# A change to a kernel

A Trainium2 kernel in raw Bass. Each change is traced through the code before it is run; then its result is given, and at the end why.

## The inputs

From the reference program:

~~~python
D_MODEL = 1024
BATCH = 1
SEQ = 512
DEPTH = 2
D_FF = 2816
MLSTM_HEADS = 4
MLSTM_HEAD_DIM = 64
MLSTM_WIDTH = MLSTM_HEADS * MLSTM_HEAD_DIM
MLSTM_CHUNK = 64
SSM_HEADS = 8
SSM_HEAD_DIM = 64
SSM_WIDTH = SSM_HEADS * SSM_HEAD_DIM
SSM_STATE = 128
SSM_GROUPS = 2
SSM_CONV = 4
SSM_CONV_DIM = SSM_WIDTH + 2 * SSM_GROUPS * SSM_STATE
SSM_CHUNK = 128
DIFF_HEADS = 4
DIFF_QK_DIM = 32
DIFF_V_DIM = 64
DIFF_WIDTH = DIFF_HEADS * DIFF_V_DIM
Q_BLOCK = 128
REL_BUCKETS = 32
REL_MAX_DIST = 128
D_MIX = MLSTM_WIDTH + SSM_WIDTH + DIFF_WIDTH
IN_SPLIT_SIZES = (MLSTM_WIDTH, MLSTM_WIDTH, MLSTM_WIDTH, MLSTM_WIDTH, MLSTM_HEADS, MLSTM_HEADS,
                  SSM_WIDTH, SSM_CONV_DIM, SSM_HEADS,
                  2 * DIFF_HEADS * DIFF_QK_DIM, 2 * DIFF_HEADS * DIFF_QK_DIM, DIFF_WIDTH)
D_IN = sum(IN_SPLIT_SIZES)
NORM_EPS = 1e-6
DEPTH_2 = 1
GRID_W = 64
CTX_LEN = 256
MIX_WIDTH = D_MODEL
DN_WIDTH = MIX_WIDTH // 2
DN_HEADS = 4
DN_HEAD_DIM = DN_WIDTH // DN_HEADS
def setup_inputs(seed=0):
    out = dict(first_inputs(seed))
    for name, value in second_inputs(seed + 1).items():
        if name != "x":
            out[name + "_2"] = value
    return out
def setup_inputs(seed=0):
    import zlib
    import numpy as np
    out = dict(_drawn_inputs(seed))
    spreads = {}
    factors = {'ssm_conv_b': 5.277,
     'ctx_2': 6.973,
     'c_ctx_2': 8.0,
     'b_mod_2': 8.0,
     'norm1_2': 8.0,
     'norm2_2': 8.0,
     'a_log_2': 3.73,
     'dn_norm_2': 8.0,
     'pool_scale_2': 4.297,
     'norm_f_2': 2.827}
    for name, (base, spread) in spreads.items():
        noise = np.random.default_rng([zlib.crc32(name.encode()), seed]).standard_normal(out[name].shape)
        drawn = base * np.exp(spread * noise) if base else spread * noise
        out[name] = __import__('jax').numpy.asarray(drawn.astype(out[name].dtype))
    for name, factor in factors.items():
        out[name] = (out[name] * factor).astype(out[name].dtype)
    return out
~~~

## The kernel

This version passes the check below. Parts that the changes do not touch are left out, as marked.

~~~python
import math
import numpy as np
import concourse.bass as bass
import concourse.mybir as mybir
from concourse.alu_op_type import AluOpType as ALU
F32 = mybir.dt.float32
FR = mybir.dt.float32r
U32 = mybir.dt.uint32
ACT = mybir.ActivationFunctionType
AX = mybir.AxisListType.X
T = 512
D = 1024
# ... lines 13 to 20 left out
SLOT = 2048
CONSTS = ["ident", "one", "b32", "GE", "GT", "LE", "LT", "NEGU", "I2"]
def const_arrays():
# ... lines 24 to 39 left out
    for g, w in enumerate((2, 4, 8, 16)):
# ... lines 41 to 47 left out
        cnt = ((hr - lr)[:, None] * (hc - lc)[None, :]).astype(np.float64).reshape(512)
        box[g] = (np.kron(R, C) - np.diag(cnt)).T
        inv[g] = 1.0 / cnt
    box = box.reshape(4, 4, 128, 512).transpose(0, 2, 1, 3).reshape(4, 128, 2048)
    return k, oh, neg.astype(np.float32), np.ascontiguousarray(box), np.tile(inv.reshape(1, 2048), (128, 1)).astype(np.float32)
COLS = [(f"{n}{l}", w) for l in range(2) for n, w in
        (("n1_", 8), ("nm_", 8), ("n2_", 8), ("cw_", 32), ("cb_", 8), ("qw_", 1), ("kw_", 1), ("yw_", 8))] + [
    ("norm1", 8), ("norm2", 8), ("cw2", 48), ("psc", 4), ("bmod", 48), ("normf", 8)]
ROWS = [(f"{n}{l}", w) for l in range(2) for n, w in
        (("gb_", 64), ("al_", 32), ("D_", 8), ("lam_", 128))] + [
    ("al2", 8), ("dtb2", 8), ("dn", 128)]
def offsets(spec):
    out, at = {}, 0
    for n, w in spec:
        out[n] = (at, w)
        at += w
    return out, at
class Count:
    def __init__(self, nc, name, k):
        self.sem, self.n, self.value, self.k = nc.alloc_semaphore(name), 0, {}, k
    def tick(self, key, by=1):
        self.n += by
        assert self.value.setdefault(key, self.n) == self.n, key
        return self.sem, by
    def at(self, key):
        return self.sem, (self.value.get(key, 1) if self.k.counting else self.value[key])
class Part:
    def __init__(self, count, name):
        self.count, self.name = count, name
    def tick(self, key, by=1):
        return self.count.tick((self.name, key), by)
    def at(self, key):
        return self.count.at((self.name, key))
class Eng:
    def __init__(self, h):
        self.h, self.seen = h, {}
    def wait_ge(self, *points):
        for sem, v in points:
            if self.seen.get(sem.name, 0) < v:
                self.seen[sem.name] = v
                self.h.wait_ge(sem, v)
class Quiet:
    def __getattr__(self, name):
        return lambda *a, **kw: self
class Ring:
    def __init__(self, k, name, slots, before=None):
        self.slots, self.count, self.released = slots, 0, {}
        self.landed = [k.count(f"{name}{i}") for i in range(len(slots))]
        self.before = before or {}
    def reserve(self, m):
        self.count += m
        return self.count - m
    def place(self, n):
        return n % len(self.slots)
    def last(self, n):
        return n - len(self.slots)
    def free(self, e, n):
        i = self.place(n)
        if n >= len(self.slots):
            for c, key in self.released.get(self.last(n), ()):
                e.wait_ge(c.at(key))
        else:
            for c, key in self.before.get(i, ()):
                e.wait_ge(c.at(key))
    def load(self, e, n, src, w=SLOT):
        i = self.place(n)
        self.free(e, n)
        e.h.dma_start(self.slots[i][:, 0:w], src).then_inc(*self.landed[i].tick(n, 16))
    def at(self, n):
        return self.landed[self.place(n)].at(n)
    def slot(self, n, w=SLOT):
        return self.slots[self.place(n)][:, 0:w]
# ... lines 120 to 126 stand in the diff
    def joined(self, k, a, b):
        a, b = self.slots[a], self.slots[b]
        at = [k.where[x[0].tensor.name] + x[0].offset for x in (a, b)]
        return len(a) == len(b) == 1 and at[0] + SLOT == at[1]
    def place(self, n):
        m = n - len(self.slots)
        return n if m < 0 else self.turns[m % len(self.turns)]
    def last(self, n):
        m = n - len(self.slots)
        return self.turns[m] if m < len(self.turns) else n - len(self.turns)
    def load(self, e, n, src):
        i, c = self.place(n), 0
        self.free(e, n)
        for part in self.slots[i]:
# ... lines 141 to 149 stand in the diff
            self.both[n + 1] = n
        else:
            self.load(e, n, src[:, 0:SLOT])
            self.load(e, n + 1, src[:, SLOT:2 * SLOT])
# ... lines 154 to 159 stand in the diff
            if a in self.wide:
                c += 4 * (n & 1)
                return self.wide[a][:, c * 512:c * 512 + 512]
        for part in self.slots[self.place(n)]:
            if c * 512 < part.shape[1]:
                return part[:, c * 512:c * 512 + 512]
            c -= part.shape[1] // 512
def mm(e, out, l, r, start=True, stop=True):
    return e.h.matmul(out, l, r, start=start, stop=stop)
def mm3(e, out, l, r, start, stop):
    mm(e, out, l[0], r[0], start, False)
    mm(e, out, l[0], r[1], False, False)
    return mm(e, out, l[1], r[0], False, stop)
def tt(e, out, a, b, op):
    return e.h.tensor_tensor(out, a, b, op)
def ts(e, out, a, s1, op0, s2=None, op1=None):
    if op1 is None:
        return e.h.tensor_scalar(out, a, s1, None, op0)
    return e.h.tensor_scalar(out, a, s1, s2, op0, op1)
def stt(e, out, a, s, b, op0, op1):
    return e.h.scalar_tensor_tensor(out, a, s, b, op0, op1)
def act(e, out, a, f, bias=0.0, scale=1.0, acc=None):
    if acc is not None:
        return e.h.activation(out, a, f, bias=bias, scale=scale, accum_out=acc)
    return e.h.activation(out, a, f, bias=bias, scale=scale)
def v3(ap, a):
    return ap.rearrange("p (a b) -> p a b", a=a)
def v4(ap, a, b):
    return ap.rearrange("p (a b c) -> p a b c", a=a, b=b)
class Space:
    def __init__(self, *regions):
        self.regions, self.used = regions, [0] * len(regions)
    def get(self, n):
        n = (n + 7) // 8 * 8
        for i, r in enumerate(self.regions):
            if self.used[i] + n <= r.shape[1]:
                self.used[i] += n
                return r[:, self.used[i] - n:self.used[i]]
        raise MemoryError(n)
class Kernel:
    def __init__(self, nc, A, out_x):
        self.nc, self.A, self.out_x, self.counting = nc, A, out_x, True
        self.counts, self.top, self.where, self.nbuf, self.unit_log = {}, 0, {}, 0, []
        self.NM = 53000 + SLOT
        self.memu = nc.alloc_sbuf_tensor_at("memu", [128, 192], U32, offset=MEM_AT + 4 * self.NM)
        self.bank = [nc.alloc_psum_tensor(f"ps{i}", [128, 512], F32) for i in range(8)]
        al = self.al
        self.ring = Ring(self, "w_landed", [al(SLOT) for _ in range(NSLOT)])
        self.kst = al(128 * len(CONSTS))
        self.K = {n: self.kst[:, i * 128:(i + 1) * 128] for i, n in enumerate(CONSTS)}
        self.CO = {n: i * 128 for i, n in enumerate(CONSTS)}
        self.sel = al(512)
        self.coff, cn = offsets(COLS)
        self.roff, rn = offsets(ROWS)
        self.cols, self.oms = al(cn), al(16)
        self.rowsf = al(max(rn, SLOT))
        self.rows = self.rowsf[:, 0:rn]
        self.MOD = v3(al(96), 48)
        self.A1, self.A2, self.Ac = al(8), al(8), al(8)
        self.ms, self.warm = al(8), al(8)
        self.sw = v3(self.fr(al(1024)), 32)
        self.swh, self.swl = self.sw[:, :, 0:16], self.sw[:, :, 16:32]
        self.xT = v3(al(4096), 8)
        self.hTf = al(4096)
        self.hT = v3(self.hTf, 8)
        self.rstd = al(512)
# ... lines 226 to 232 left out
        self.early = self.at(self.NM - SLOT, SLOT)
        self.base = self.top
        self.w_hi, self.w_lo, self.w_used = self.count("w_hi"), self.count("w_lo"), self.count("w_used")
# ... lines 236 to 240 left out
    def count(self, name):
        if name not in self.counts:
            self.counts[name] = Count(self.nc, name, self)
        return self.counts[name]
    def at(self, a, n, dt=F32):
        h = self.nc.alloc_sbuf_tensor_at(f"b{self.nbuf}", [128, n], dt, offset=MEM_AT + 4 * a)
        self.nbuf += 1
        self.where[h.name] = a
        return h[:, :]
    def al(self, n):
# ... lines 251 to 254 left out
        assert self.top <= self.NM - SLOT, (self.top, self.NM)
        return self.at(a, n)
    def reset(self, to=None):
        self.top = self.base if to is None else to
# ... lines 259 to 272 left out
class Stage:
    def __init__(self, k, kind, name):
        self.k, self.name = k, name
        self.P, self.S, self.V, self.G = (Part(k.count(f"{kind}_{n}"), name) for n in ("sums", "acts", "vecs", "pools"))
# ... lines 277 to 288 left out
    def __init__(self, kind, n, half, src, tag, nf=8):
        self.kind, self.n, self.half, self.src, self.tag, self.nf = kind, n, half, src, tag, nf
class Dense(Stage):
    after, presplit = None, False
# ... lines 293 to 296 left out
    def add(self, kind, src, w, tag, nf=8):
        n = self.k.ring.reserve(1)
# ... lines 299 to 314 left out
    def load_sp(self, e, i):
        it = self.items[i]
        if it.half == 0:
            self.k.ring.load(e, it.n, *it.src)
    def views(self, i):
        it, u = self.items[i], (self.g0 + i) % 3
        slot = self.k.ring.slot(it.n, it.src[1])
# ... lines 322 to 332 left out
    def split_act(self, e, i):
        hi, lo, src = self.views(i)
        e.wait_ge(self.k.ring.at(self.items[i].n))
# ... lines 336 to 341 left out
    def split_lo(self, e, i):
        hi, lo, src = self.views(i)
        e.wait_ge(self.S.at(("hi", i)))
        tt(e, lo, src, hi.bitcast(F32), ALU.subtract).then_inc(*self.lower(i).tick(("lo", i)))
        if self.items[i].half:
            self.k.ring.released[self.items[i].n] = [(self.lower(j), ("lo", j)) for j in (i - 1, i)]
# ... lines 348 to 353 left out
    def fm_pe(self, e, i, bank, n, src, ready, order=range(8)):
# ... lines 355 to 361 left out
    def tok_pe(self, e, i, bank, src, ready, tiles=(0, 1)):
        half = self.items[i].half
        w = [self.views(j) for j in (i - half, i - half + 1)]
        for t in [2 * half + j for j in tiles]:
            c = slice(t * 128, t * 128 + 128)
# ... lines 367 to 415 left out
    def scale_act(self, e, bank, n, dst, full=None):
# ... lines 417 to 424 left out
    def scale_dve(self, e, n, src, dst, scale_col, shift_col=None, full=None, behind=()):
# ... lines 426 to 471 left out
class Begin(Dense):
    def __init__(self, k):
        super().__init__(k, "begin", "start")
        self.items = []
        self.dma = {n: k.count(f"in_{n}") for n in ("cols", "k_const")}
        self.dx = [k.count(f"in_x{i}") for i in range(4)]
# ... lines 478 to 483 left out
        k, A, after = self.k, self.k.A, self.after
# ... lines 485 to 500 left out
        k, after = self.k, self.after
# ... lines 502 to 511 left out
class Modulation(Stage):
    def __init__(self, k, host):
# ... lines 514 to 519 left out
        self.dma = {n: k.count(f"in_{n}") for n in ("k_oh", "rel_bias", "k_neg", "smallw", "rows", "F_out", "bias", "crow")}
# ... lines 521 to 523 left out
    def after_item(self, n):
# ... lines 525 to 528 left out
        if 0 <= j < 12 and r < 4:
            if r % 2 == 0:
                self.load[2 * j + r // 2] = self.k.ring.reserve(1)
            out = out + [("mod", 4 * j + r)]
        return out
    def sp(self, e, name, i):
        k, A = self.k, self.k.A
        if name == "begin":
            for h in range(4):
                r = slice(32 * h, 32 * h + 32)
# ... lines 539 to 544 left out
        elif name == "mod" and i % 2 == 0:
            self.k.ring.load(e, self.load[i // 2], self.k.A["wmod"][i // 2])
    def pe(self, e, name, i):
        k, B = self.k, self.k.bank
        if name == "rel":
# ... lines 550 to 552 left out
            for h in range(4):
                r = slice(32 * h, 32 * h + 32)
# ... lines 555 to 570 left out
    def dve(self, e, name, i):
# ... lines 572 to 590 left out
        elif name == "mod":
            n = self.load[i // 2]
            w = k.ring.slot(n)[:, 1024 * (i % 2):1024 * (i % 2) + 1024]
            e.wait_ge(k.ring.at(n), self.V.at("silu"))
# ... lines 595 to 600 left out
            if i % 2:
                k.ring.released[n] = [(self.V, ("mod", i, 1 if i < 16 else 0))]
# ... lines 603 to 687 left out
class Delta(Stage):
    HALVES = (slice(0, 64), slice(64, 128))
    SETUP = ("soft", "beta", "decay", "cum", "first")
    NAMES = ("kk", "tr", "lev0", "lev1", "lev2", "lev3", "lev4", "lev5", "Tt", "Y", "Z", "off", "ex", "wu", "state")
    def __init__(self, k, name, nt, kT, Kt, Vt, qT, ab, O, groups, parts, al, host=None):
        super().__init__(k, "delta", name)
        self.ready, self.after = host is None, None
# ... lines 695 to 774 left out
    def cs(self, step, j):
        return slice(self.tile(step, j) * 128, self.tile(step, j) * 128 + 128)
    def half(self, j):
        return (0, 64) if j < 4 else (64, 0)
    def pe_step(self, e, name, r):
        k, P, S, V, G, K = self.k, self.P, self.S, self.V, self.G, self.k.K
        nt, n8 = self.nt, 8 * self.nt
        s, J = self.rounds[r]
        R = (slice(0, 64), slice(64, 128))
        if name == "cum":
# ... lines 785 to 789 left out
            for i in range(nt):
                for dr in range(2):
                    c = slice(8 * i + 4 * dr, 8 * i + 4 * dr + 4)
# ... lines 793 to 797 left out
        for j in J if name not in self.SETUP else ():
# ... lines 799 to 810 left out
            elif name == "kk":
                kh = self.kT[:, j % 4, self.cs(s, j)]
# ... lines 813 to 815 left out
                if self.qT is None:
                    p = mm(e, B[:, 0:128], kh, kh)
                else:
                    p = mm(e, v3(B[:, 0:256], 2), kh, self.qk[:, :, j % 4, self.cs(s, j)])
                p.then_inc(*P.tick((s, j, "kk")))
# ... lines 821 to 879 left out
    def pair_pe(self, e, lev, s, pair):
        P, S, V = self.P, self.S, self.V
        R = (slice(0, 64), slice(64, 128))
# ... lines 883 to 901 left out
    def act_step(self, e, name, r):
        k, P, S, V = self.k, self.P, self.S, self.V
# ... lines 904 to 928 left out
        for j in J if name not in self.SETUP else ():
# ... lines 930 to 934 left out
            elif name == "kk" and not self.ready:
# ... lines 936 to 965 left out
    def weights(self, e, r, j, part):
        K, s = self.k.K, self.rounds[r][0]
        if r:
            e.wait_ge(self.P.at((*self.old(r, j), "ex")))
        ts(e, self.XB[j % self.m], K["GT"] if j < 4 else K["LT"], self.sc(self.x, s, j), ALU.mult).then_inc(
            *part.tick((s, j, "XB")))
    def dve_step(self, e, name, r):
        k, P, S, V, G, K = self.k, self.P, self.S, self.V, self.G, self.k.K
# ... lines 974 to 1005 left out
        elif name == "first":
            e.wait_ge(V.at(("x", nt - 1)))
            for j in J:
                self.weights(e, 0, j, V)
        for j in J if name not in self.SETUP else ():
            q = j % self.m
            B = self.B[q]
            if name == "kk":
                e.wait_ge(P.at((s, j, "kk")), G.at((s, j, "mask")))
# ... lines 1015 to 1063 left out
        if name == "lev4" and r + 1 < len(self.rounds) and not self.ready:
            for j in self.rounds[r + 1][1]:
                self.weights(e, r + 1, j, V)
    def pool_step(self, e, name, r):
        k, S, G = self.k, self.S, self.G
        s, J = self.rounds[r]
        if name == "lev1" and r + 1 < len(self.rounds) and self.ready:
            for j in self.rounds[r + 1][1]:
                self.weights(e, r + 1, j, G)
# ... lines 1073 to 1097 left out
        elif name == "lev0" and self.ready and self.kept(s):
            for j in J:
                q, c = j % self.m, slice((j % 4) * 128, (j % 4) * 128 + 128)
# ... lines 1101 to 1107 left out
class Context(Conv):
    def __init__(self, k, host):
# ... lines 1110 to 1123 left out
        self.dma = k.count("in_ctx")
# ... lines 1125 to 1144 left out
        src, dst = (self.kT, self.Kt) if m < 2 else (self.vT, self.Vt)
# ... lines 1146 to 1151 left out
        k, P, S, V, B = self.k, self.P, self.S, self.V, self.k.bank
# ... lines 1153 to 1179 left out
        k, P, S, V, B = self.k, self.P, self.S, self.V, self.k.bank
# ... lines 1181 to 1199 left out
        k, P, S, V, B = self.k, self.P, self.S, self.V, self.k.bank
# ... lines 1201 to 1228 left out
class FFN(Dense):
    def __init__(self, k, idx, nm, guest=None):
# ... lines 1231 to 1243 left out
        for grp in range(4):
            nf = min(self.f0[grp + 1], NF) - self.f0[grp]
            for f in range(self.f0[grp], self.f0[grp] + nf, 2):
                g, u = k.ring.reserve(1), k.ring.reserve(1)
                for h in range(2):
                    self.put(Item("fm", g, h, (k.A["wg"][idx, f // 2], SLOT), ("gate", f + h)))
                    self.put(Item("fm", u, h, (k.A["wu"][idx, f // 2], SLOT), ("up", f + h)))
            for d in range(0, 8, 2):
                n = k.ring.reserve(1)
# ... lines 1253 to 1259 left out
    def put(self, item):
# ... lines 1261 to 1263 left out
        for name, j in self.guest.after_item(len(self.mine) - 1) if self.guest else ():
            if name == "item":
                if j % 2 == 0:
                    self.guest.n = self.k.ring.reserve(1)
                self.guest.at_item.append(len(self.items))
                self.items.append(Item("fm", self.guest.n, j % 2, (self.k.A["win2"][2 + j // 2], SLOT), ("item", j)))
# ... lines 1270 to 1287 left out
    def place(self, i):
        return self.mine.index(i)
    def bank(self, i):
        return self.k.bank[self.place(i) % 4]
    def read(self, i):
        tag = self.items[i].tag
        return self.V.at(tag if tag[0] == "down" else ({"gate": "g", "up": "both"}[tag[0]], tag[1]))
    def group(self, f):
        return min((f + self.shift) // 6, 3)
    def steps(self):
        yield from self.first()
        late = 3 if self.before.name == "start" else 1
        for i in range(len(self.items)):
            if i or late < 3:
                yield from self.ahead(i)
            yield "sum", i
            if i == late - 1:
                yield "norm", 0
                for j in range(late):
                    yield "read", j
            elif i >= late:
# ... lines 1309 to 1321 left out
    def pe(self, e):
        k, P, S, V = self.k, self.P, self.S, self.V
        for name, i in self.steps():
# ... lines 1325 to 1330 left out
            elif name == "sum":
# ... lines 1332 to 1336 left out
                n = self.place(i)
# ... lines 1338 to 1353 left out
    def act(self, e):
        k, P, S, V = self.k, self.P, self.S, self.V
        self.enter(e)
        for name, i in self.steps():
# ... lines 1358 to 1370 left out
            elif name == "read" and tag[0] == "up":
# ... lines 1372 to 1378 left out
                e.wait_ge(V.at(("both", f)))
# ... lines 1380 to 1388 left out
    def dve(self, e):
        k, P, S, V = self.k, self.P, self.S, self.V
        self.enter(e)
        for name, i in self.steps():
# ... lines 1393 to 1411 left out
            elif name == "read" and tag[0] == "up":
# ... lines 1413 to 1419 left out
                tt(e, t, t, self.bank(i)[:, :], ALU.mult).then_inc(*V.tick(("both", f)))
# ... lines 1421 to 1433 left out
class Mixer(Dense):
# ... lines 1435 to 1438 left out
    def __init__(self, k, l):
# ... lines 1440 to 1471 left out
        self.both = [v3(cut(2112, 260), 4), v3(cut(2624, 260), 4)]
# ... lines 1473 to 1486 left out
        for kind, name, first, n in (("fm", "xbc", 2, 4), ("fm", "qk", 0, 2), ("tok", "V1", 8, 1), ("fm", "dqk", 6, 2),
                                     ("tok", "dv", 12, 1), ("tok", "z", 10, 2), ("tok", "mo", 9, 1)):
            for i in range(n):
                self.add(kind, win[first + i], SLOT, (name, i))
        self.np = len(self.items)
        for blk in range(4):
            self.add("fm", k.A["wout"][l, blk], SLOT, ("out", blk))
# ... lines 1494 to 1597 left out
    def steps(self):
# ... lines 1599 to 1601 left out
        for i in range(self.np):
            late = self.items[i].kind == "tok" and self.items[i].half
            if not late and i not in (2, 22, 24):
                yield from self.ahead(i)
            if i > 19:
                for m in range(3):
                    yield ("third", (i, m)) if m < 2 else ("sum", i)
                    if m == 2 and late and i < 25:
# ... lines 1610 to 1621 left out
            if late:
# ... lines 1623 to 1664 left out
    def put(self, i):
# ... lines 1666 to 1669 left out
        t = slice(2 * half, 2 * half + 2)
# ... lines 1671 to 1693 left out
    def pe(self, e):
        k, P, S, V, G, K, B = self.k, self.P, self.S, self.V, self.G, self.k.K, self.k.bank
        for name, i in self.steps():
# ... lines 1697 to 1770 left out
            elif name == "mA":
                h, r0 = i, (i % 2) * 64
                qh, kh = self.qk[r0:r0 + 64, h // 2, :], self.qk[r0:r0 + 64, 2 + h // 2, :]
# ... lines 1774 to 1780 left out
                for s in range(4):
                    c = slice(s * 128, s * 128 + 128)
                    p = mm(e, B[2 + h % 2][:, c], kh[:, c], qh[:, c])
# ... lines 1784 to 1794 left out
            elif name == "mS":
                e.wait_ge(S.at(("mK", 1)), V.at("Vw"))
                for h in range(4):
                    g, r = h // 2, slice((h % 2) * 64, (h % 2) * 64 + 64)
# ... lines 1799 to 1802 left out
            elif name == "mI":
                e.wait_ge(V.at(("C", 2, 1)))
                for q in range(2):
                    r = slice(q * 64, q * 64 + 64)
# ... lines 1807 to 1811 left out
            elif name == "mB":
                h = i
                if h:
                    e.wait_ge(V.at(("both", h - 1)), V.at(("dmean", h - 1)))
# ... lines 1816 to 1849 left out
            elif name == "sA":
                h, g = i, i // 4
                if h % 4 == 0:
                    e.wait_ge(V.at(("xbc", 6 + g)), V.at(("skip", 3)) if h else S.at(("xs", 3)))
                    for s in range(4):
                        c = slice(3 + s * 128, 131 + s * 128)
# ... lines 1856 to 1860 left out
            elif name == "sB":
# ... lines 1862 to 1865 left out
                for t in range(4):
                    c = slice(t * 128, t * 128 + 128)
# ... lines 1868 to 1877 left out
            elif name == "sS":
                e.wait_ge(V.at(("X2", i)), V.at(("inter", 0, 3)) if i else S.at(("bT", 1)))
                for s in range(3):
                    p = mm(e, self.wide(s), self.BT[:, i, s * 128:s * 128 + 128], self.X2[:, s, :])
                p.then_inc(*P.tick(("sS", i)))
            elif name == "sI":
                e.wait_ge(V.at(("S", i, 3)), V.at(("xbc", 6 + i)))
                for t in range(1, 4):
                    p = mm(e, self.wide(t - 1), self.xbc[:, 6 + i, 3 + t * 128:131 + t * 128], self.St[:, t - 1, :])
# ... lines 1887 to 1900 left out
    def wide(self, s):
# ... lines 1902 to 1906 left out
    def third_pe(self, e, i, m):
# ... lines 1908 to 1912 left out
        for n in range(cut[m], cut[m + 1]):
# ... lines 1914 to 1917 left out
            at = slice((2 * half + t) * 128, (2 * half + t) * 128 + 128)
# ... lines 1919 to 1923 left out
        k, P, S, V, B = self.k, self.P, self.S, self.V, self.k.bank
# ... lines 1925 to 1957 left out
        P, S, V, B = self.P, self.S, self.V, self.k.bank
# ... lines 1959 to 1976 left out
        P, S, V, B = self.P, self.S, self.V, self.k.bank
# ... lines 1978 to 1997 left out
    def act(self, e):
        k, P, S, V, G, B = self.k, self.P, self.S, self.V, self.G, self.k.bank
        self.enter(e)
        for name, i in self.steps():
# ... lines 2002 to 2020 left out
            elif name == "sum" and i < self.np:
# ... lines 2022 to 2040 left out
                else:
# ... lines 2042 to 2045 left out
                    if it.tag[0] == "z":
                        e.wait_ge(V.at(("both", 3)))
# ... lines 2048 to 2097 left out
            elif name == "mB":
                o = self.both[i % 2]
                e.wait_ge(V.at(("both", i)))
# ... lines 2101 to 2123 left out
            elif name == "sA":
# ... lines 2125 to 2128 left out
                for s in range(4):
                    c = slice(s * 128, s * 128 + 128)
# ... lines 2131 to 2172 left out
    def dve(self, e):
        k, P, S, V, K, B, G = self.k, self.P, self.S, self.V, self.k.K, self.k.bank, self.G
        self.enter(e)
        for name, i in self.steps():
# ... lines 2177 to 2239 left out
            elif name == "mref":
# ... lines 2241 to 2249 left out
                for q in range(2):
                    r = slice(64 * q, 64 * q + 64)
# ... lines 2252 to 2273 left out
            elif name == "mB":
                h = i
                o, den = self.both[h % 2], self.den[h % 2][:, 0:4].unsqueeze(2)
# ... lines 2277 to 2279 left out
                tt(e, o, v3(B[6][:, 0:260], 4), self.mI[:, h % 2, h // 2, :, :], ALU.add).then_inc(*V.tick(("both", h)))
# ... lines 2281 to 2305 left out
            elif name == "sA":
# ... lines 2307 to 2319 left out
                for s in range(4):
                    c = slice(s * 128, s * 128 + 128)
# ... lines 2322 to 2331 left out
            elif name == "sS":
                e.wait_ge(P.at(("sS", i)), S.at("wexp"))
                e.h.tensor_copy(self.St[:, 0, :], self.wide(0)).then_inc(*V.tick(("S", i, 1)))
                for t in (1, 2):
# ... lines 2336 to 2339 left out
                    tt(e, new, self.wide(t), new, ALU.add).then_inc(*V.tick(("S", i, t + 1)))
            elif name == "sI":
                e.wait_ge(P.at(("sI", i)), S.at("wexp"))
                for t in range(1, 4):
                    s = self.St[:, t - 1, :]
                    tt(e, v3(s, 4), v3(self.wide(t - 1), 4), self.per_head(self.eL, t, i), ALU.mult).then_inc(
# ... lines 2346 to 2474 left out
        k, P, S, V, B = self.k, self.P, self.S, self.V, self.k.bank
# ... lines 2476 to 2498 left out
class Mixer2(Conv):
    def __init__(self, k):
# ... lines 2501 to 2522 left out
        self.dma, self.dma_inv = k.count("in_poolw"), k.count("in_inv")
        self.items = []
        w = k.A["win2"]
        for blk, kind in ((0, "fm"), (1, "fm"), (6, "gate"), (2, "fm"), (3, "fm"), (7, "gate"), (4, "fm"), (5, "fm"),
                          (8, "ut"), (9, "ut")):
            self.add("fm" if kind == "fm" else "tok", w[blk], SLOT, (kind, blk))
        self.number()
        self.last_gate = max(i for i, it in enumerate(self.items) if it.tag[0] == "gate")
        self.nbox = k.ring.reserve(4)
        self.bx = [v3(k.fr(k.ring.slot(self.nbox + g)), 4) for g in range(4)]
        self.ends = [(self.V, "O"), (self.S, ("mT", 3)), (self.P, ("pool", 3))]
    def sp(self, e):
        for i in range(len(self.items)):
            self.load_sp(e, i)
        for g in range(4):
            self.k.ring.load(e, self.nbox + g, self.k.A["k_box"][g])
# ... lines 2539 to 2589 left out
    def tok_pe(self, e, i, bank, src, ready):
        half = self.items[i].half
        for a in range(2):
# ... lines 2593 to 2595 left out
            for t in range(2):
                c = slice((2 * half + t) * 128, (2 * half + t) * 128 + 128)
# ... lines 2598 to 2610 left out
    def reach(self, g, t):
        w = 2 << g
        return slice(64 * max(0, 2 * t - w // 2 + 1), 64 * min(8, 2 * t + 2 + w // 2))
    def box_pe(self, e, g, bank, bx):
        wide = sorted(range(4), key=lambda t: self.reach(g, t).start - self.reach(g, t).stop)
        for part in (self.uhi4, self.ulo4):
            for t in wide:
                first = part is self.uhi4 and t == wide[0]
                c = slice(0, 512) if first else self.reach(g, t)
                p = mm(e, bank[:, c], part[:, t, g, :], bx[:, t, c], first, part is self.ulo4 and t == wide[3])
        return p
    def cut(self, i):
        _, blk, half = self.items[i].tag
        return slice(2 * half, 2 * half + 2), slice(2 * (blk % 2), 2 * (blk % 2) + 2)
    def box_act(self, e, g):
        e.wait_ge(self.k.ring.at(self.nbox + g))
        e.h.copy(self.bx[g], v3(self.k.ring.slot(self.nbox + g), 4)).then_inc(*self.S.tick(("bx", g)))
    def turn(self, m):
        t = m % 4
        src, dst = (self.kT, self.Kt) if m < 4 else (self.vT, self.Vt)
        return [src[:, i, t * 128:t * 128 + 128] for i in range(4)], dst[:, t, :]
    def pe(self, e):
        k, P, S, V, B = self.k, self.P, self.S, self.V, self.k.bank
        self.enter(e)
        for name, i in self.steps():
# ... lines 2636 to 2678 left out
            elif name == "box":
# ... lines 2680 to 2687 left out
                k.ring.released[n] = [(P, ("box", i))] + (self.delta.ends if i >= 2 else [])
# ... lines 2689 to 2707 left out
        k, P, S, V, B = self.k, self.P, self.S, self.V, self.k.bank
# ... lines 2709 to 2755 left out
        k, P, S, V, B = self.k, self.P, self.S, self.V, self.k.bank
# ... lines 2757 to 2813 left out
class MixerOut(Dense):
    def __init__(self, k, m, delta):
# ... lines 2816 to 2818 left out
        at = k.where[m.O.tensor.name]
# ... lines 2820 to 2823 left out
        self.dma = k.count("in_router")
# ... lines 2825 to 2831 left out
        for blk in range(4):
            self.add("fm", k.A["wout2"][0, blk], SLOT, ("out", blk))
# ... lines 2834 to 2848 left out
    def during(self, r, name):
        if r < 3:
            return {"ex": [("gate", 0)] if r == 0 else [], "wu": [("hi", r)], "state": [("lo", r)]}.get(name, [])
        return {"kk": [("square", 1)], "tr": [("square", 2)], "lev0": [("root", 1)], "lev5": [("scale", 1), ("pool", 0)],
# ... lines 2853 to 2863 left out
    def rooted(self, t):
        return slice(4, 12) if t == 1 else slice(4 * t, 4 * t + 4)
# ... lines 2866 to 2876 left out
    def scale_piece(self, e, t):
        e.wait_ge(self.S.at(("root", 1 if t == 2 else t)), self.G.at(("gate", t)))
        for c in range(4 * t, 4 * t + 4):
            h = slice(128 * (c % 4), 128 * (c % 4) + 128)
# ... lines 2881 to 2922 left out
        k, P, S, V, B = self.k, self.P, self.S, self.V, self.k.bank
# ... lines 2924 to 2950 left out
        k, P, S, V, B = self.k, self.P, self.S, self.V, self.k.bank
# ... lines 2952 to 2970 left out
        k, P, S, V, B = self.k, self.P, self.S, self.V, self.k.bank
# ... lines 2972 to 2996 left out
class Experts(Dense):
    def __init__(self, k, m):
        super().__init__(k, "exp", "exp")
        al = k.al
        at = k.where[k.units.tensor.name]
        htf = k.at(at, 4096)
        self.ht, self.out = v3(htf, 4), v3(htf, 4)
        k.reset(at + 4096)
        self.lg, self.mx = v3(al(64), 4), v3(al(4), 4)
        self.ex = [al(512), al(512)]
        self.wk = [x[0:32, 0:256] for x in self.ex]
        self.vals, self.vT, self.ixf, self.idxf, self.iot = al(64), al(8), al(8), al(64), al(512)
        self.later, self.first_won, self.far, self.best = al(8)[:, 0:1], al(8), al(16), al(8)
        self.rev, self.ms = al(128), al(16)
        assert k.top <= at + 6144
        k.reset(k.where[m.qkf.tensor.name])
        self.xe, self.xeT = al(1024), v3(al(1024), 8)
        later_a = al(2048)
        assert k.top <= k.where[m.gate.tensor.name]
        k.reset(k.where[m.gate.tensor.name])
        yef = al(2048)
        self.yhi, self.ylo = k.fr(yef[:, 0:1024]), k.fr(yef[:, 1024:2048])
        assert k.top <= k.where[m.O.tensor.name]
        k.reset(k.where[m.O.tensor.name])
        self.hid, self.hidT = al(1024), v3(al(1024), 8)
        later_b = al(2048)
        assert k.top <= k.where[m.utf.tensor.name]
        self.oh = [k.fr(x) for x in k.two]
        self.xt = [self.xe, later_a[:, 0:1024], later_b[:, 0:1024], later_b[:, 1024:2048]]
        self.rows = [later_a[:, 1024:1536], later_a[:, 1536:2048], k.two[0], self.iot]
        half = lambda a: [a[:, 0:SLOT], a[:, SLOT:2 * SLOT]]
        span = lambda a, n, skip=0: k.at(k.where[a.tensor.name] + skip, n)
        worn = span(m.poolw, SLOT)
        tables, states = span(k.kst, 1536, 256), span(k.ctxS, 1024)
        inner = span(m.O, SLOT)
        self.slots = [[a] for a in (*half(k.low), m.utf, m.rawf[:, 0:SLOT])] + [
            [tables, states[:, 512:1024]], [k.rowsf[:, 0:SLOT]], [inner], [span(k.sw, 1024), k.rstd, states[:, 0:512]]] + [
            [a] for a in (*k.ring.slots, k.b4f, worn, *half(k.hTf), yef, later_a, *half(htf), later_b, k.early)]
        self.idx, self.ixT = k.memu[:, 0:64], k.memu[:, 64:72]
        self.dma = {n: k.count(f"d_{n}") for n in ("h",)}
        self.gat = [k.count(f"gather{i}") for i in range(8)]
        self.ring = Once(k, "e_landed", self.slots, (6, 7, 16, 17, 20, 21),
                         ((0, 1), (2, 3), (4, 5), (8, 9), (10, 11), (12, 13), (14, 15), (18, 19)))
        assert sorted(self.ring.wide) == [0, 2, 8, 10, 14, 18]
        self.stored = [k.count(f"out_x{i}") for i in range(4)]
    def weights(self, n):
        pr, m, kh = n // 24, n % 24 // 4, n % 4 // 2
        w, half = [("eg", 0), ("eu", 0), ("eg", 1), ("eu", 1), ("ed", 0), ("ed", 1)][m]
        return self.k.A[w][4 * pr + 2 * half + kh]
    def load_first(self, e, n):
        x = n % 2
        self.ring.load(e, n, self.weights(n)[:, x * SLOT:x * SLOT + SLOT])
    def sp(self, e):
        k = self.k
        before, S = self.ring.before, self.S
        for i in (0, 1, 2, 3, 4, 12, 13):
            before[i] = self.delta.ends
        before[5] = [(self.before.G, ("gate", 3))]
        before[16] = [(self.before.V, ("normed", 15))]
        for i in range(4):
            old = [n for n in range(k.ring.count - 4, k.ring.count) if n % 4 == i][0]
            before[8 + i] = k.ring.released.get(old, ())
        before[14] = before[15] = before[17] = [(self.before.P, ("sum", 7))]
        before[7] = [(self.V, "logits")]
        before[6] = before[20] = [(self.P, ("ht", 7))]
        before[18] = before[19] = [(self.dma["h"], 3)]
        for n in (21, 0, 1, 2, 3, 4, 5, 12, 13, 16, 8, 9, 10, 11, 14, 15, 17, 7):
            self.load_first(e, n)
        for i in range(4):
            e.wait_ge(S.at(("ht", 2 * i + 1)))
# ... lines 3067 to 3074 stand in the diff
        for c in self.stored:
# ... lines 3076 to 3091 stand in the diff
            p = self.k.tr(e, self.k.bank[6 + h][:, c * 128:c * 128 + 128], src[:, kk * 128:kk * 128 + 128])
        p.then_inc(*self.P.tick((name, pr, h)))
    def xT_pe(self, e, pr):
        e.wait_ge(self.gat[pr].at(0))
        for h in range(2):
            if pr:
                e.wait_ge((self.S if h else self.V).at(("hidT", pr - 1, h)))
            self.tr_pe(e, "xT", pr, h, self.xe)
    def y_pe(self, e, pr):
        P, V = self.P, self.V
        for c in range(8):
            e.wait_ge(V.at(("ye", pr, 1)), V.at(("oh", pr)))
            if c >= 4:
                e.wait_ge(V.at(("y", pr, c - 4)))
            elif c >= 2:
                e.wait_ge(V.at(("xT", pr + 1, c - 2)))
            b, f = self.k.bank[4 + c % 4], slice(c * 128, c * 128 + 128)
            mm(e, b[:, :], self.yhi[:, f], self.oh[pr % 2], True, False)
            mm(e, b[:, :], self.ylo[:, f], self.oh[pr % 2], False, True).then_inc(*P.tick(("y", pr, c)))
    def row_pe(self, e, j):
        k = self.k
        e.wait_ge(self.V.at(("y", 6, 4 + j)))
        for c in range(4):
            n = 4 * (j % 2) + c
            f = k.MOD[:, 40 + n, 0:1] if j < 2 else k.col("normf", n)
            p = mm(e, k.bank[4 + j][:, c * 128:c * 128 + 128], f.to_broadcast([128, 128]), k.K["ident"])
        p.then_inc(*self.P.tick(("row", j)))
    def xtbank(self, i):
        return self.k.bank[(6, 7, 4, 5)[i]]
    def xt_pe(self, e, h):
        for i in range(4):
            e.wait_ge(self.V.at(("y", 6, 7)), self.S.at(("xt", 0, i) if h else ("row", (2, 3, 0, 1)[i])))
            for c in range(4):
                p = self.k.tr(e, self.xtbank(i)[:, c * 128:c * 128 + 128], self.k.xT[:, 4 * h + c, i * 128:i * 128 + 128])
            p.then_inc(*self.P.tick(("xt", h, i)))
    def zbank(self, h, i):
        return self.k.bank[i if h == 0 else (6, 7, 4, 5)[i]]
    def z_pe(self, e, h):
        S, V = self.S, self.V
        for y in (self.yhi, self.ylo):
            for i in range(4):
                if y is self.yhi:
                    e.wait_ge(S.at(("yhi", h)))
                    e.wait_ge(V.at(("hid", 7, i // 2)) if h == 0 else (V.at(("hidT", 7, 0)), S.at(("hidT", 7, 1)), V.at(("t", 0)),
                                                                      V.at(("t", 1)))[i])
                else:
                    e.wait_ge(V.at(("ylo", h)))
                p = mm(e, self.zbank(h, i)[:, :], self.oh[1][:, i * 128:i * 128 + 128], y[:, h * 512:h * 512 + 512],
                       y is self.yhi, y is self.ylo)
                if y is self.ylo:
                    p.then_inc(*self.P.tick(("z", h, i)))
    def pe(self, e):
        k, P, S, V, B = self.k, self.P, self.S, self.V, self.k.bank
        self.enter(e)
        for t in range(4):
            p = mm(e, B[7][:, t:t + 1], k.nacc[:, t * 128:t * 128 + 128], k.K["one"][:, 0:1])
        p.then_inc(*P.tick("norm"))
        for m in range(8):
            if m == 3:
                e.wait_ge(V.at("aff"))
                for t in range(2):
                    p = k.tr(e, B[2][0:32, t * 128:t * 128 + 128], self.lg[:, 2 * t:2 * t + 2, :].rearrange("p a b -> p (a b)"))
                p.then_inc(*P.tick("aff"))
            self.ht_pe(e, m)
        e.wait_ge(V.at("wk"), V.at("rev"))
        for src, rev, b, name in ((self.vals, self.rev[:, 64:128], 0, "vT"), (self.idxf, self.rev[:, 0:64], 2, "ixT")):
# ... lines 3158 to 3165 left out
        for pr in range(8):
# ... lines 3167 to 3212 left out
        k, P, S, V, B = self.k, self.P, self.S, self.V, self.k.bank
# ... lines 3214 to 3224 left out
        for pr in range(8):
# ... lines 3226 to 3285 left out
    def final_dve(self, e):
        P, S, V, B = self.P, self.S, self.V, self.k.bank
        for h in range(2):
            cs, t = slice(h * 512, h * 512 + 512), self.ex[h]
# ... lines 3290 to 3315 left out
        P, V = self.P, self.V
# ... lines 3317 to 3330 left out
    def dve(self, e):
        k, P, S, V, B, lg, mx = self.k, self.P, self.S, self.V, self.k.bank, self.lg, self.mx
# ... lines 3333 to 3378 left out
        tt(e, self.ixf, B[2][:, 0:8], self.far[:, 8:16], ALU.subtract).then_inc(*V.tick("apart"))
        e.wait_ge(V.at("won"), V.at("apart"))
# ... lines 3381 to 3388 left out
        for pr in range(8):
# ... lines 3390 to 3405 left out
            for h in range(2):
                cs = slice(h * 512, h * 512 + 512)
# ... lines 3408 to 3412 left out
        k, P, V, G = self.k, self.P, self.V, self.G
# ... lines 3414 to 3421 left out
        for pr in range(8):
# ... lines 3423 to 3428 left out
def build(nc, A, out_x):
# ... lines 3430 to 3443 left out
    n = k.ring.count
    space = Space(m.utf, m.rawf, *(k.ring.slots[i % 4] for i in (n + 2, n + 3)))
# ... lines 3446 to 3448 left out
    d.after = MixerOut(k, m, d)
# ... lines 3450 to 3452 left out
        b.before = a
        if a.name[:3] in ("sta", "ffn", "mix") and b.name[:3] in ("ffn", "mix") and a.name != "mixb":
            a.after, b.presplit = b, True
        if a.name[:3] == "ffn":
            a.pre_next = b.name[:3] == "ffn" or b.name in ("mix0", "mix1")
    def sync(h):
        e = Eng(h)
        for s in stages:
            for _ in s.sp(e) or ():
                pass
    def scalar(h):
        e = Eng(h)
        for s in stages:
            for _ in s.act(e):
                pass
    def vector(h):
        e = Eng(h)
        for s in stages:
            for _ in s.dve(e):
                pass
    def gpsimd(h):
        e = Eng(h)
        for s in stages:
            for _ in s.pool(e) or ():
                pass
    def tensor(h):
        e = Eng(h)
        for s in stages:
            for _ in s.pe(e):
                pass
    for f in (tensor, vector, scalar, gpsimd, sync):
        f(Quiet())
    for c in k.counts.values():
        c.n = 0
    k.counting = False
    with nc.Block() as block:
        block.sync(sync)
        block.scalar(scalar)
        block.vector(vector)
        block.gpsimd(gpsimd)
        block.tensor(tensor)
def lay_out(i):
    f = lambda a: np.asarray(a)
    o = {}
    def blocks(w, nk, nc_):
        K_, N = w.shape
        a = w.reshape(K_ // (128 * nk), nk, 128, N // nc_, nc_).transpose(3, 0, 2, 1, 4)
        return a.reshape(-1, 128, nk * nc_)
    pairs = [("ffn1", 0), ("ffn2", 0), ("ffn1", 1), ("ffn2", 1)]
    o["wg"] = np.stack([blocks(f(i[n + "_w_gate"])[l], 8, 256) for n, l in pairs])
    o["wu"] = np.stack([blocks(f(i[n + "_w_up"])[l], 8, 256) for n, l in pairs])
    two = lambda a: a.reshape(4, 2, 128, -1).transpose(0, 2, 1, 3).reshape(4, 128, -1)
    for j, (n, l) in enumerate(pairs):
        cut = [0, 768, 1536, 2304, FF] if j == 0 else [0, 512, 1280, 2048, FF]
        for g in range(4):
            rows_ = f(i[n + "_w_down"])[l, cut[g]:cut[g + 1]]
            o[f"wd{j}_{g}"] = two(blocks(rows_, rows_.shape[0] // 128, 128))
    w = f(i["w_in"])
    fm = np.concatenate([w[:, :, 0:512], w[:, :, 1544:2568], w[:, :, 2576:3088], w[:, :, 512:1024],
                         w[:, :, 1032:1544], w[:, :, 3088:3344]], 2)
    o["win"] = np.stack([blocks(fm[l], 8, 256) for l in range(2)])
    o["wout"] = np.stack([blocks(f(i["w_out"])[l], 8, 256) for l in range(2)])
    w2 = f(i["w_in_2"])[0]
    o["win2"] = blocks(np.concatenate([w2[:, 0:1536], w2[:, 1552:2576]], 1), 8, 256)
    o["wout2"] = blocks(f(i["w_out_2"])[0], 8, 256)[None]
    o["wmod"] = f(i["w_mod_2"])[0].T.reshape(24, 2, 128, 1024).transpose(0, 2, 1, 3).reshape(24, 128, 2048)
# ... lines 3519 to 3525 stand in the diff
    o["poolw"] = f(i["pool_w_2"])[0].transpose(1, 0, 2).reshape(128, 512)
    c8 = lambda a: a.reshape(-1, 128).T
    cols, rows = {}, {}
    for l in range(2):
        cols[f"n1_{l}"] = c8(f(i["ffn1_norm_w"])[l])
        cols[f"nm_{l}"] = c8(f(i["mix_norm_w"])[l])
        cols[f"n2_{l}"] = c8(f(i["ffn2_norm_w"])[l])
        cols[f"cw_{l}"] = f(i["ssm_conv_w"])[l].reshape(4, 8, 128).transpose(2, 1, 0).reshape(128, 32)
        cols[f"cb_{l}"] = c8(f(i["ssm_conv_b"])[l])
        cols[f"qw_{l}"] = np.tile(f(i["diff_q_norm_w"])[l].reshape(64), 2)[:, None]
        cols[f"kw_{l}"] = np.tile(f(i["diff_k_norm_w"])[l].reshape(64), 2)[:, None]
        gb = np.concatenate([f(i["mlstm_gate_bias"])[l].reshape(8), f(i["ssm_dt_bias"])[l]])
        rows[f"gb_{l}"] = np.tile(gb, 4)
        rows[f"al_{l}"] = np.tile(f(i["ssm_A_log"])[l], 4)
        rows[f"D_{l}"] = f(i["ssm_D"])[l]
        yw = [f(i["mlstm_norm_w"])[l], f(i["ssm_norm_w"])[l], np.tile(f(i["diff_subln_w"])[l], 4)]
        cols[f"yw_{l}"] = c8(np.concatenate(yw))
        rows[f"lam_{l}"] = f(i["diff_lambda"])[l].reshape(128)
    cols["norm1"] = c8(f(i["norm1_2"])[0])
    cols["norm2"] = c8(f(i["norm2_2"])[0])
    cols["normf"] = c8(f(i["norm_f_2"]))
    cols["cw2"] = f(i["conv_w_2"])[0].reshape(4, 12, 128).transpose(2, 1, 0).reshape(128, 48)
    cols["psc"] = c8(f(i["pool_scale_2"])[0])
    cols["bmod"] = c8(f(i["b_mod_2"])[0])
    rows["al2"] = f(i["a_log_2"])[0].reshape(8)
    rows["dtb2"] = f(i["dt_bias_2"])[0].reshape(8)
    rows["dn"] = f(i["dn_norm_2"])[0]
    o["cols"] = np.concatenate([cols[n] for n, _ in COLS], 1)
    o["rows"] = np.tile(np.concatenate([rows[n] for n, _ in ROWS])[None], (128, 1))
    o["rel_bias"] = f(i["rel_bias"])
    o["xt"] = k8(f(i["x"])[0].T)
    o["ctxt"] = k8(f(i["ctx_2"])[0].T)
    o["k_const"], o["k_oh"], o["k_neg"], o["k_box"], o["k_inv"] = const_arrays()
    return {n: np.ascontiguousarray(a) for n, a in o.items()}
def kernel(**inputs):
    import concourse.bacc as _bacc
    from concourse.bass_utils import run_bass_kernel_spmd as _run
    nc = _bacc.Bacc("TRN2", target_bir_lowering=False, num_devices=1, dynamic_dma_scratch_size=SCRATCH)
    arrays = {"in_" + n: a for n, a in lay_out(inputs).items()}
    A = {n[3:]: nc.dram_tensor(n, a.shape, mybir.dt.from_np(a.dtype), kind="ExternalInput").ap()
         for n, a in arrays.items()}
    out = nc.dram_tensor("out_x", (T, D), F32, kind="ExternalOutput").ap()
    build(nc, A, out)
    r = _run(nc, [arrays], core_ids=[0])
    return r.results[0]["out_x"].reshape(1, T, D)
~~~

## The check

Each version is built for the chip and then run in the instruction-level simulator with its race detector on. The run must end, and the outputs must be finite and agree with the reference within bounds. A version can fail by a data race, a semaphore race, a deadlock, NaN or inf, wrong values, a read of memory that it has not written, or a refusal by the build. The simulator fills memory that was never written with NaN and refuses most reads of bytes that still belong to an earlier tile. The race detector takes semaphore waits and drains, with what follows from them, as order. Queue order serves between TensorE's matmuls and transposes, except in the row-tile case below; on another engine it does not order a compute instruction's write after an earlier compute instruction's read, whatever the distance. It also counts as data races, when nothing orders them, two engines on one PSUM bank and 32-partition quadrant, reads included; two matmuls from different row tiles of one tiling mode into one bank and quadrant; and two Pool instructions in which different Q7 cores both read or both write the same 16 partitions, the cores being counted from each operand's start partition. A wait on an engine's compute instruction covers its earlier compute instructions. Most reads of SBUF or PSUM bytes last written under another tensor's name are refused, padding included.

## Change 1, to the kernel above

~~~diff
--- before.py
+++ after.py
@@ -120,7 +120,8 @@
 class Once(Ring):
     def __init__(self, k, name, slots, once, pairs):
         super().__init__(k, name, slots)
-        self.both = {}
+        self.both, self.apart = {}, {}
+        self.late = [k.count(f"{name}_late{i}") for i in range(2)]
         self.wide = {a: k.at(k.where[slots[a][0].tensor.name] + slots[a][0].offset, 2 * SLOT) for a, b in pairs if self.joined(k, a, b)}
         self.turns = [i for p in pairs for i in p]
         assert sorted(self.turns + list(once)) == list(range(len(slots)))
@@ -141,9 +142,15 @@
             w = part.shape[1]
             e.h.dma_start(part, src[:, c:c + w]).then_inc(*self.landed[i].tick(n if c + w == SLOT else (n, c), 16))
             c += w
-    def load_two(self, e, n, src):
+    def load_two(self, e, n, src, whole=True):
         i = self.place(n)
         if n >= len(self.slots) and i in self.wide:
+            if not whole:
+                for x in range(2):
+                    self.free(e, n + x)
+                    c = slice(x * SLOT, x * SLOT + SLOT)
+                    e.h.dma_start(self.wide[i][:, c], src[:, c]).then_inc(*self.landed[self.place(n + x)].tick(n + x, 16))
+                return
             self.free(e, n)
             self.free(e, n + 1)
             e.h.dma_start(self.wide[i], src).then_inc(*self.landed[i].tick(n, 16))
@@ -154,6 +161,19 @@
     def at(self, n):
         n = self.both.get(n, n)
         return self.landed[self.place(n)].at(n)
+    def load_four(self, e, n, src):
+        for c in range(4):
+            if c % 2 == 0:
+                self.free(e, n + c // 2)
+            to = self.landed[self.place(n + c // 2)] if c % 2 == 0 else self.late[c // 2]
+            self.apart[n, c] = to
+            e.h.dma_start(self.half_slot(n, c), src[:, 1024 * c:1024 * c + 1024]).then_inc(*to.tick(n + c // 2, 16))
+    def half_slot(self, n, c):
+        return self.wide[self.place(n)][:, 1024 * c:1024 * c + 1024]
+    def piece_at(self, n, c):
+        if (n, c) in self.apart:
+            return self.apart[n, c].at(n + c // 2)
+        return self.at(n + c // 2)
     def chunk(self, n, c):
         if n >= len(self.slots):
             a = self.place(n & ~1)
@@ -3067,8 +3087,9 @@
             e.h.dma_start(k.hd.ap()[i * 128:i * 128 + 128, :], self.ht[:, i, :]).then_inc(*self.dma["h"].tick(i, 16))
         for n in (20, 6, 18, 19):
             self.load_first(e, n)
-        for n in range(len(self.slots), 192, 2):
-            self.ring.load_two(e, n, self.weights(n))
+        for n in range(len(self.slots), 190, 2):
+            self.ring.load_two(e, n, self.weights(n), n > len(self.slots))
+        self.ring.load_four(e, 190, self.weights(190))
         for i in range(4):
             e.wait_ge(self.S.at(("out", i)), self.V.at(("out", i)))
             e.h.dma_start(k.out_x[i * 128:(i + 1) * 128, :], self.out[:, i, :]).then_inc(*self.stored[i].tick(0, 16))
@@ -3076,16 +3097,20 @@
             e.wait_ge(c.at(0))
         yield
     def wide_pe(self, e, pr, m, bank, src, halves=(0, 1)):
+        P = self.P
         for kh in halves:
             n = 24 * pr + 4 * m + 2 * kh
-            e.wait_ge(self.ring.at(n), self.ring.at(n + 1))
             for c in range(4):
                 kk = kh * 4 + c
+                e.wait_ge(self.ring.piece_at(n, c))
                 for x in range(2):
-                    p = mm(e, bank[64 * x:64 * x + 64, :], src[:, kk, 64 * x:64 * x + 64], self.ring.chunk(n + x, c), kk == 0, kk == 7)
-            p.then_inc(*self.P.tick(("w", pr, m, kh)))
-            for x in range(2):
-                self.ring.released[n + x] = [(self.P, ("w", pr, m, kh))]
+                    p = mm(e, bank[64 * x:64 * x + 64, :], src[:, kk, 64 * x:64 * x + 64],
+                           self.ring.chunk(n + c // 2, 2 * (c % 2) + x), kk == 0, kk == 7)
+                if c == 1:
+                    p.then_inc(*P.tick(("front", pr, m, kh)))
+            p.then_inc(*P.tick(("w", pr, m, kh)))
+            self.ring.released[n] = [(P, ("front", pr, m, kh))]
+            self.ring.released[n + 1] = [(P, ("w", pr, m, kh))]
     def tr_pe(self, e, name, pr, h, src):
         for c in range(4):
             kk = 4 * h + c
@@ -3519,7 +3544,7 @@
     o["crow"] = np.tile(np.concatenate([f(i["c_2"])[0].reshape(-1), f(i["c_ctx_2"]).reshape(-1)])[None], (128, 1))
     for n, k in (("eg", "w_gate_2"), ("eu", "w_up_2"), ("ed", "w_down_2")):
         w = f(i[k])[0]
-        o[n] = w.reshape(8, 2, 2, 4, 128, 2, 512).transpose(0, 5, 2, 4, 1, 3, 6).reshape(32, 128, 4096)
+        o[n] = w.reshape(8, 2, 2, 4, 128, 2, 512).transpose(0, 5, 2, 4, 3, 1, 6).reshape(32, 128, 4096)
     k8 = lambda a: a.reshape(8, 128, -1).transpose(1, 0, 2).reshape(128, -1)
     sm = [np.concatenate([w_[:, 1024:1032], w_[:, 2568:2576]], 1) for w_ in f(i["w_in"])]
     o["smallw"] = np.concatenate([k8(sm[0]), k8(sm[1]), k8(w2[:, 1536:1552]), k8(f(i["w_router_2"])[0])], 1)
~~~

### Trace

1. The hunks, in order.
- `Once.__init__`: adds `self.apart` and two semaphores `e_landed_late0/1`.
- `load_two`: adds `whole=False`, two DMAs into the halves of `self.wide[i]`, ticking `landed[place(n + x)]`.
- New `load_four`, `half_slot`, `piece_at`: four 1024-column DMAs into `wide[place(n)]`; semaphores `landed` and `late`; dictionary `apart`.
- `Experts.sp`: the loop ends at 190; its first trip is not whole; `load_four` for n = 190.
- `wide_pe`: a wait per c, new `chunk` indices, a new P tick "front", separate releases for n and n + 1.
- `lay_out`: swaps two axes of `eg`, `eu`, `ed`.

2. Slot count and places. The list has 4 + 4 + (4 ring slots, `b4f`, `worn`, 2 of `hTf`, `yef`, `later_a`, 2 of `htf`, `later_b`, `early`) = 22 slots. This agrees with 6 `once` entries plus 16 turns. `turns` = [0,1,2,3,4,5,8,9,10,11,12,13,14,15,18,19], and `wide` = {0,2,8,10,14,18}.
- n = 22: m = 0, place 0, wide. n = 23: place 1. `last(22)` = 0, `last(23)` = 1.
- n = 190: m = 168, 168 % 16 = 8, place 10, wide, so `half_slot` finds its key. n = 191: place 11. `last` gives 174 and 175, with places turns[152 % 16 = 8] = 10 and 11.

3. Layout against indices. The reshape axes are (pr, x, kh, c, p, half, 512). The old order per partition was (x, c, 512). The new transpose `(0, 5, 2, 4, 3, 1, 6)` gives (c, x, 512), so piece (c, x) starts at column (2c + x)·512 of 4096. `weights` indexes `4 * pr + 2 * half + kh`, and axes 0, 5, 2 are unchanged.
- Wide path: `chunk(n + c // 2, 2 * (c % 2) + x)` adds `4 * (n & 1)` with n even, giving index 4(c//2) + 2(c%2) + x = 2c + x. It matches.
- Plain path: slot n holds columns 0:2048 (c = 0, 1) and slot n + 1 holds c = 2, 3. `load_first` uses `x = n % 2` halves, and `weights(n)` equals `weights(n + 1)` for even n because `kh = n % 4 // 2`. Local index 2(c%2) + x lies in 0..3.
- Split slots 4 and 7 walk parts of 1536+512 and 1024+512+512 columns; indices 0..3 resolve as `load` wrote them.
- `kk == 0` and `kk == 7` and the output partitions 64x:64x+64 keep their order, so accumulation is the same sum. Values agree.

4. First trip, n = 22, `whole` False. x = 0 runs `free(22)`, waiting on `released[0]` = ("front", 0, 0, 0), then writes `wide[0][:, 0:2048]`. Is slot 0 still read after "front"? Slot n is read only for c = 0, 1, and the tick sits on the matmul c = 1, x = 1. The Trainium skill, "TensorE: Matmul & The Clock Gate", states that matmuls start and end in program order, and the check lets a wait on an engine's compute instruction cover its earlier compute instructions. Both overwrites follow their last readers.
- Semaphores: `landed[0]` goes 16 (key 0) to 32 (key 22), `landed[1]` 16 to 32 (key 23). `both[23]` is not set, so `at(23)` reads `landed[1]` at 32. Can the second increment overtake the first? The DMA of 22 follows "front", which follows PE's wait on `landed[0]` ≥ 16 at c = 0; the DMA of 23 follows "w", after PE's wait on `landed[1]` ≥ 16 at c = 2. One DMA per semaphore is in flight.
- Names: written through `self.wide[0]` and read by `chunk` through `self.wide[0]`, since 22 ≥ 22. The read carries the writer's name.

5. Middle trip, n = 38, whole. It waits on `released[22]` = ("front", 0, 5, 1) and `released[23]` = ("w", 0, 5, 1), since 22 = 4·5 + 2·1. It ticks `landed[0]` to 48 and sets `both[39] = 38`. On PE, `piece_at(38, 0)` waits for 48; c = 2 maps 39 to 38, already in `seen`. The whole 4096 columns landed at that value. For a plain pair such as n = 26 (places 4, 5), c = 0 waits on `at(26)` and c = 2 on `at(27)`, each before the first read of its slot. Slot 4's two parts share `landed[4]`, and key n is the last tick, the full count of 32 per load.

6. Last trip, `load_four(190)`.
- c = 0: `free(190)` waits on ("front", 7, 1, 1), since 174 = 168 + 4 + 2; writes 0:1024; ticks `landed[10]` key 190.
- c = 1: no wait; writes 1024:2048, inside slot 10. The SP sequencer already passed the wait at c = 0 before issuing. Ticks `late[0]` to 16.
- c = 2: `free(191)` waits on ("w", 7, 1, 1); writes 2048:3072; ticks `landed[11]` key 191, from 16 (key 11 only, as later loads were whole) to 32.
- c = 3: writes 3072:4096; ticks `late[1]` to 16.
The Trainium skill, "DMA: Bandwidth & Descriptors", warns that two DMAs in flight on one semaphore can fill each other's count. Here four DMAs use four semaphores. The earlier increments of `landed[10]` (key 174) and `landed[11]` (key 11) were waited on by PE before the releases.
- Reads: piece c covers columns (2c + x)·512, that is 1024c to 1024c + 1024, which is what DMA c wrote under `wide[10]`. `piece_at(190, c)` waits on that DMA's semaphore with key `n + c // 2`, the key used in `tick`.

7. Is `apart` filled when PE needs it? The counting pass runs tensor first with `apart` empty, so `piece_at` falls to `at`, which returns a default while `counting`. Sync runs last and fills `apart`, `both` and the values. In the real pass `released` is already complete from the counting pass, and `apart[190, c].value` holds its key. `at(191)`, which has no `both` entry, is not called for this pair because (190, 2) is in `apart`.

8. The new "front" tick. The P count gains 96 increments, one per (pr, m, kh). All waits go by key, and both passes tick in the same order, so the assert in `tick` holds. Each matmul carries one `then_inc`: "front" on c = 1, "w" on c = 3. The callers in `Experts.pe` and the value of `SCRATCH` are in lines left out. `halves` does not alter keys.

9. The removed wait `e.wait_ge(self.ring.at(n), self.ring.at(n + 1))`. It ordered PE after both loads; steps 4 to 6 place each part before its first read. It named no other semaphore. Could the change form a cycle? SP waits on "front" or "w" of items at least 16 earlier, or of first-round slots; PE reaches "front" (0, 0, 0) needing only load 0 from the ring, issued before the loop. PE's wait for item n stands where it did and its wait for n + 1 comes later, and the PE increments that SP waits for come no later. The final stores still follow the loads on SP.

10. Legality and space. The new DMAs are SP-issued, fp32 to fp32, 128 partitions, contiguous rows, incrementing by 16. No SBUF or PSUM is added. Two semaphores are added; the total cannot be formed from the printed lines.

11. Weighing. No certain fault was found. The riskiest new access is the c = 1 DMA of `load_four` into columns 1024:2048, closed by `self.free(e, n + c // 2)` at c = 0 waiting on ("front", 7, 1, 1). Next is the half overwrite at n = 22, closed by `self.ring.released[n] = [(P, ("front", pr, m, kh))]`. The semaphore total is the open item. The version is expected to pass.

Verdict before the run: it passes the check (chance of passing: 90 in 100).

### Result

The version passed the check.

## Why change 1 passed

A near version read memory that it had not written, or went out of bounds:

~~~text
RuntimeError: Attempt to read data for sbuf tensor b379_429 (id: 386) accessed memory that's potentially conflicting with
  - b24_74 (line 260, 
~~~

From that version to this one:

~~~diff
--- before.py
+++ after.py
@@ -145,5 +145,11 @@
     def load_two(self, e, n, src, whole=True):
         i = self.place(n)
-        if n >= len(self.slots) and i in self.wide and whole:
+        if n >= len(self.slots) and i in self.wide:
+            if not whole:
+                for x in range(2):
+                    self.free(e, n + x)
+                    c = slice(x * SLOT, x * SLOT + SLOT)
+                    e.h.dma_start(self.wide[i][:, c], src[:, c]).then_inc(*self.landed[self.place(n + x)].tick(n + x, 16))
+                return
             self.free(e, n)
             self.free(e, n + 1)
~~~

The most fragile place is the first trip of the loop, n = 22, where `n > len(self.slots)` makes `whole` False. `place(22)` is 0, which is in `self.wide`, so `chunk` returns `self.wide[a][:, c * 512:c * 512 + 512]` for items 22 and 23 however they were loaded. `wide[0]` is a separate tensor made by `k.at` over slots 0 and 1.

The rule comes from the check: most reads of SBUF or PSUM bytes last written under another tensor's name are refused. The line that satisfies it is `e.h.dma_start(self.wide[i][:, c], src[:, c])`, which writes both halves under the name TensorE reads.

The near version tested `i in self.wide and whole`, so n = 22 fell to `self.load`, which writes through `self.slots[i]`, the halves of `k.low`. The addresses and waits were the same; only the name differed. The message reports a read of `b379_429` conflicting with `b24_74`. These are likely `wide[0]` and the tensor behind `k.low`; the message does not name them further.

In the passing kernel `load_two` (n = 22 to 189) and `load_four` (n = 190, 191) write every n ≥ 22 at a wide place through `self.wide`, and `chunk` reads items below 22 through the slots. A run on a chip: not run.

The trace in hindsight. Step 4 decided it: "written through `self.wide[0]` and read by `chunk` through `self.wide[0]`" is the access the near version broke. Step 11 ranked the c = 1 DMA of `load_four` above it and weighed n = 22 for ordering, not for the name.

Step 8's callers of `wide_pe` stand in left-out lines. Step 9's cycle argument rested on them too. The result settles step 10's open doubt: the two added semaphores fit the build. It also shows no deadlock and no reported race in the simulator.

To carry over. When a load into aliased SBUF (one wide tensor over two slots) gains a new branch, check for each item that the DMA writes through the same tensor name that the reader's accessor returns.
